# A change to a kernel

A Trainium2 kernel in raw Bass. Each change is traced through the code before it is run; then its result is given, and at the end why.

## The inputs

From the reference program:

~~~python
D_MODEL = 1024
BATCH = 1
SEQ = 1024
DEPTH = 2
N_HEADS = 8
HEAD_DIM = 64
ATT_WIDTH = N_HEADS * HEAD_DIM
POOL_GROUPS = 4
POOL_WIDTH = D_MODEL - ATT_WIDTH
POOL_GROUP_DIM = POOL_WIDTH // POOL_GROUPS
POOL_WINDOWS = (2, 4, 8, 16)
MIX_WIDTH = ATT_WIDTH + POOL_WIDTH
IN_WIDTH = 3 * ATT_WIDTH + POOL_WIDTH
DILATED_BRANCHES = ((128, 1), (512, 4), (2048, 16))
ROT_DIM = HEAD_DIM // 4
ROPE_THETA = 500000.0
N_EXPERT_GROUPS = 4
EXPERTS_PER_GROUP = 4
N_EXPERTS = N_EXPERT_GROUPS * EXPERTS_PER_GROUP
TOP_K_IN_GROUP = 2
D_EXPERT = D_MODEL // 4
RMS_EPS = 1e-6
NEG_INF = -1e30
kernel_name = "hybrid_dilated_attn_pool_hiermoe"
_drawn_inputs = setup_inputs
def setup_inputs(seed: int = 0) -> dict:
    key = jax.random.key(seed)
    ks = jax.random.split(key, 16)
    f32 = jnp.float32
    nrm = lambda k, shape: jax.random.normal(k, shape, dtype=f32)
    return {
        "x": nrm(ks[0], (BATCH, SEQ, D_MODEL)),
        "norm1_gain": 1.0 + 0.02 * nrm(ks[1], (DEPTH, D_MODEL)),
        "w_in": nrm(ks[2], (DEPTH, D_MODEL, IN_WIDTH)) * D_MODEL ** -0.5,
        "q_norm_gain": 1.0 + 0.02 * nrm(ks[3], (DEPTH, HEAD_DIM)),
        "k_norm_gain": 1.0 + 0.02 * nrm(ks[4], (DEPTH, HEAD_DIM)),
        "w_pool": nrm(ks[5], (DEPTH, POOL_GROUPS, POOL_GROUP_DIM, POOL_GROUP_DIM)) * POOL_GROUP_DIM ** -0.5,
        "pool_scale": 1.0 + 0.02 * nrm(ks[6], (DEPTH, POOL_WIDTH)),
        "w_out": nrm(ks[7], (DEPTH, MIX_WIDTH, D_MODEL)) * MIX_WIDTH ** -0.5,
        "norm2_gain": 1.0 + 0.02 * nrm(ks[8], (DEPTH, D_MODEL)),
        "w_group": nrm(ks[9], (DEPTH, D_MODEL, N_EXPERT_GROUPS)) * D_MODEL ** -0.5,
        "b_group": 0.01 * nrm(ks[10], (DEPTH, N_EXPERT_GROUPS)),
        "w_router": nrm(ks[11], (DEPTH, D_MODEL, N_EXPERTS)) * D_MODEL ** -0.5,
        "b_router": 0.01 * nrm(ks[12], (DEPTH, N_EXPERTS)),
        "w_gate": nrm(ks[13], (DEPTH, N_EXPERTS, D_MODEL, D_EXPERT)) * D_MODEL ** -0.5,
        "w_up": nrm(ks[14], (DEPTH, N_EXPERTS, D_MODEL, D_EXPERT)) * D_MODEL ** -0.5,
        "w_down": nrm(ks[15], (DEPTH, N_EXPERTS, D_EXPERT, D_MODEL)) * D_EXPERT ** -0.5,
    }
def setup_inputs(seed=0):
    import zlib
    import numpy as np
    out = dict(_drawn_inputs(seed))
    spreads = {}
    factors = {'q_norm_gain': 6.743, 'k_norm_gain': 8.0, 'b_group': 2.873, 'b_router': 4.261}
    for name, (base, spread) in spreads.items():
        noise = np.random.default_rng([zlib.crc32(name.encode()), seed]).standard_normal(out[name].shape)
        drawn = base * np.exp(spread * noise) if base else spread * noise
        out[name] = __import__('jax').numpy.asarray(drawn.astype(out[name].dtype))
    for name, factor in factors.items():
        out[name] = (out[name] * factor).astype(out[name].dtype)
    return out
~~~

## The kernel

This version passes the check below. Parts that the changes do not touch are left out, as marked.

~~~python
import math
from contextlib import ExitStack
import numpy as np
import concourse.bass as bass
from concourse import mybir
P = 128
DEPTH, SEQ, D = 2, 1024, 1024
HEADS, HD = 8, 64
ATT = HEADS * HD
NG, GD = 4, 128
POOL_WINDOWS = (2, 4, 8, 16)
BRANCHES = ((128, 1), (512, 4), (2048, 16))
ROT, THETA = HD // 4, 500000.0
EG, EPG = 4, 4
NE, FE = EG * EPG, 256
EPS = 1e-6
NEG = -1e30
T = SEQ // P
K = D // P
PAIRS = HEADS // 2
BLOCKS = (2 * SEQ - NE) // P + NE
# ... lines 22 to 34 left out
G1, G2, PSC = 0, K, 2 * K
ROWS_A = HEADS * T
GQK = 2 * K + NG
BIAS_R = GQK + 2 * HD
NPAR = BIAS_R + NR
RING = 3
SLOTS = 4
# ... lines 42 to 59 left out
    for at, table in zip((C_COS, C_SIN), both):
# ... lines 61 to 70 left out
def trunk(nc, x, norm1_gain, w_in, q_norm_gain, k_norm_gain, w_pool, pool_scale, w_out,
# ... lines 72 to 75 left out
    ds = bass.ds
    ctx = ExitStack()
    with ctx:
        def sb(name, shape, dt=f32):
            return ctx.enter_context(nc.sbuf_tensor(name, shape, dt))
        def sem(name):
# ... lines 82 to 87 stand in the diff
        AT_U = AT_V + T * ATT
        AT_K = AT_U + NG * (PAD + SEQ)
        AT_Q = AT_K + 4 * SEQ
        big_start = -(-nc.sbuf_base // 32) * 32
        big = sb("big", [P, AT_Q + 4 * SEQ])
        def part(name, at, size):
            return nc.alloc_sbuf_tensor_at(name, [P, size], f32r, offset=big_start + 4 * at)[:, :]
        W = big[:, 0:AT_V].rearrange("p (c k n) -> p c k n", c=4, k=K)
        v_r = big[:, AT_V:AT_U]
        uT = big[:, AT_U:AT_K].rearrange("p (g s) -> p g s", g=NG)
        kT_r = big[:, AT_K:AT_Q]
        qT_r = big[:, AT_Q:AT_Q + 4 * SEQ]
        arena_start = -(-nc.sbuf_base // 32) * 32
        AT_A = (arena_start - big_start) // 4
        A = sb("arena", [P, 8192])
# ... lines 103 to 105 left out
        par = sb("par", [P, NPAR])
# ... lines 107 to 111 left out
        block_e = sb("block_e", [P, 32], i32)
        start_i = sb("start_i", [P, NE + 1], i32)
        ps = ctx.enter_context(nc.psum_tensor("ps", [P, 8, 512], f32))
        qT = qT_r[:, :].rearrange("p (a s) -> p a s", a=PAIRS)
        kT = kT_r[:, :].rearrange("p (a s) -> p a s", a=PAIRS)
        attT, poolT = qT, kT
        v = v_r[:, :].rearrange("p (t c) -> p t c", t=T)
        u_flat = big[:, AT_U:AT_U + K * 512]
        gate_bits = A[:, 7680:7680 + 6 * T].bitcast(i32).rearrange("p (k c) -> p k c", k=3)
# ... lines 121 to 127 stand in the diff
        HALF_IN = K * 512 // 2
        w_o = [W[:, h, :, :] for h in range(2)]
        w_o_lo = [part(f"w_o_lo{h}", h * K * 512, K * 512) for h in range(2)]
        w_o_hi = [part(f"w_o_hi{h}", (2 + h) * K * 512, K * 512) for h in range(2)]
        cat_hi = [part(f"cat_hi{i}", AT_V + i * D, D).rearrange("p (k n) -> p k n", n=P) for i in range(2)]
        cat_lo = [part(f"cat_lo{i}", AT_V + (2 + i) * D, D).rearrange("p (k n) -> p k n", n=P) for i in range(2)]
        par_rows = kT_r[0:DEPTH * GQK, 0:P]
        AT_E, E_GU, E_ALL = AT_V // 2, K * 2 * FE, K * 2 * FE + 2 * D
# ... lines 136 to 140 left out
        def ring(at, size, n=2, inner=None):
# ... lines 142 to 155 left out
        att = kT_r.rearrange("p (a t c) -> p a t c", a=PAIRS, c=P)
        prT = ring(3072, SEQ, inner=P)
        pr = ring(5120, SEQ) + [A[:, 2048:3072]]
        xs2 = ring(2048, D)
        h2T = ring(4096, D, inner=P)
        in_row = A[:, 4096:5120].bitcast(f16).rearrange("p (c r) -> p c r", r=P)
        in_block = A[:, 5120:5376].bitcast(f16).rearrange("p (c b) -> p c b", b=32)
# ... lines 163 to 169 stand in the diff
        ident = cst[:, C_ID:C_ID + P]
        low = cst[:, C_LOW:C_LOW + P]
        ones = cst[:, C_ONE:C_ONE + P]
# ... lines 173 to 180 left out
        win_split = sem("win_split")
# ... lines 182 to 212 left out
        op_done = sem("op_done")
        x_upd = sem("x_upd")
        sd2 = sem("sd2")
        xs2_ready = sem("xs2_ready")
        xt2_done = sem("xt2_done")
        h2T_ready = sem("h2T_ready")
        rt_done = sem("rt_done")
        logits = sem("logits")
        ge_ready = sem("ge_ready")
        ge_exp = sem("ge_exp")
        dm_ready = sem("dm_ready")
        dm_exp = sem("dm_exp")
        onehots = sem("onehots")
        ranks = sem("ranks")
        located = sem("located")
        listed = sem("listed")
        rows_known = sem("rows_known")
        routed = sem("routed")
        gate_parts = sem("gate_parts")
        gates_listed = sem("gates_listed")
        y_whole = sem("y_whole")
        x_whole = sem("x_whole")
# ... lines 235 to 240 stand in the diff
        a_t_done = sem("a_t_done")
        aT_ready = sem("aT_ready")
        dn_done = sem("dn_done")
        y0_ready = sem("y0_ready")
        y1_ready = sem("y1_ready")
        rows_t = sem("rows_t")
        rows_in = sem("rows_in")
        s_passed = sem("s_passed")
        def upto(l, per_layer, n):
            return l * per_layer + n + BIAS
# ... lines 251 to 257 left out
        s_wout = [sem(f"s_wout{c}") for c in range(2)]
        s_wpool = sem("s_wpool")
        s_tok = [sem(f"s_tok{i}") for i in range(2)]
# ... lines 261 to 266 stand in the diff
        USES = [(BLOCKS + RING - 1 - i) // RING for i in range(RING)]
        class Chain:
            def __init__(self, eng, s):
                self.eng, self.s, self.n = eng, s, 0
            def link(self, ins):
                ins.then_inc(self.s, 1)
# ... lines 273 to 300 left out
        def first(t):
            return isinstance(t, int) and t == 0
        def last(t, n):
            return isinstance(t, int) and t == n - 1
        def spread(ap, n):
            return ap.unsqueeze(2).to_broadcast([ap.shape[0], ap.shape[1], n])
        places, at = {}, 6656
# ... lines 308 to 315 left out
        at = 0
# ... lines 317 to 322 left out
        def R(name, inner=None):
# ... lines 324 to 327 left out
        def _(sp):
            sp.sem_inc(w_loaded, BIAS)
            sp.dma_start(xr[:, 0, :], x[0, 0:P, :]).then_inc(s_x[0], 16)
# ... lines 331 to 334 left out
            def load_in(l, i, c):
                win = w_in[ds(l, 1), :, :].rearrange("a (k p) n -> p (a k) n", p=P)
                for g in range(2):
                    k = slice(g * K // 2, (g + 1) * K // 2)
                    sp.dma_start(raw_in[i][:, k, :], win[:, k, c * 512:(c + 1) * 512]).then_inc(s_win[i][g], 16)
            load_in(0, 1, 2)
            sp.dma_start(cst[:, C_ID + P:C_ALL], consts[:, C_ID + P:C_ALL]).then_inc(s_cst, 16)
            for l in range(DEPTH):
                for src, at, n in ((q_norm_gain, GQK, HD), (k_norm_gain, GQK + HD, HD), (b_group, BIAS_R, EG),
                                   (b_router, BIAS_R + EG, NE)):
                    sp.dma_start(par_all[:, l, at:at + n], src[l, :].partition_broadcast(P)).then_inc(s_par, 16)
            sp.wait_ge(s_ms, 2)
            with sp.Fori(0, DEPTH) as l:
                wout = w_out[ds(l, 1), :, :].rearrange("a (k p) n -> p (a k) n", p=P)
# ... lines 349 to 354 stand in the diff
                    .then_inc(s_wpool, 16)
                with sp.If(l > 0):
                    sp.wait_ge(x_whole, upto(l, 1, 0))
                    sp.sem_inc(s_passed, 1)
                    for t in range(2):
                        sp.dma_start(xr[:, t, :], out[t * P:(t + 1) * P, :]).then_inc(s_again[t], 16)
# ... lines 361 to 363 left out
                    for i in range(RING):
                        sp.wait_ge(s_xg[i], l * (16 * USES[i]))
                        sp.sem_inc(s_passed, 1)
                    sp.wait_ge(s_add, upto_added(l, 0))
                    sp.sem_inc(s_passed, 1)
                    for t in range(2, T):
                        sp.dma_start(xr[:, t, :], out[t * P:(t + 1) * P, :]).then_inc(s_again[t], 16)
                    for t in range(2, T):
                        sp.wait_ge(s_again[t], l * 16)
                        sp.sem_inc(x_ready, 1)
# ... lines 374 to 379 stand in the diff
                    sp.dma_start(w_o[h], wout[:, :, h * 512:(h + 1) * 512]).then_inc(s_wout[h], 16)
                def load_expert(e, slot):
                    at = e + l * NE
                    for w, c in ((w_gate, 0), (w_up, FE)):
                        sp.dma_start(w_gu[slot][:, :, c:c + FE],
                                     w.rearrange("l e (k p) f -> p (l e) k f", p=P)[:, ds(at, 1), :, :]
                                     .rearrange("p a k f -> p (a k) f")).then_inc(s_w[slot], 16)
                    sp.dma_start(w_dn[slot],
                                 w_down.rearrange("l e (k p) f -> p (l e) k f", p=P)[:, ds(at, 1), :, :]
                                 .rearrange("p a k f -> p (a k) f")).then_inc(s_w[slot], 16)
                def report(slot, use):
# ... lines 391 to 402 stand in the diff
                report(0, 0)
                sp.wait_ge(routed, upto(l, 1, 1))
                sp.sem_inc(s_passed, 1)
                with sp.Fori(1, NE // SLOTS) as g:
                    for i in range(SLOTS):
                        e, slot = g * SLOTS + i, (i + 2) % SLOTS
                        ended = sp.value_load(start_i[0:1, ds(e - SLOTS + 1, 1)], min_val=0, max_val=BLOCKS)
                        sp.wait_ge(dn_done, upto(l, BLOCKS, ended))
# ... lines 411 to 416 stand in the diff
            nc.gpsimd.memset(st[:, 159:160], EPS).then_inc(s_ms, 1)
            nc.gpsimd.memset(start_i[:, :], BLOCKS).then_inc(s_ms, 1)
# ... lines 419 to 424 left out
            pool.dma_start(xr[:, 1, :], x[0, P:2 * P, :]).then_inc(s_x[1], 16)
            pool.wait_ge(s_win[1][1], 16)
            for t in range(2, T):
                pool.dma_start(xr[:, t, :], x[0, t * P:(t + 1) * P, :]).then_inc(s_x[t], 16)
# ... lines 429 to 438 left out
            with pool.Fori(0, DEPTH) as l:
# ... lines 440 to 448 left out
                def pool_group(g):
# ... lines 450 to 463 left out
                    ins = nc.gpsimd.tensor_tensor(out=u[:, PAD:], in0=src[:, PAD:], in1=u[:, PAD:],
# ... lines 465 to 487 left out
                def load_rows(j, slot, m):
                    if not first(j):
                        pool.wait_ge(xtm_done, upto(l, BLOCKS, j - RING + 1))
                        pool.wait_ge(s_xg[slot], l * (16 * USES[slot]) + 16 * m)
                        pool.sem_inc(s_passed, 1)
# ... lines 493 to 495 left out
                def add_rows(j):
                    pool.wait_ge(y_whole, upto(l, BLOCKS, j + 1))
                    pool.sem_inc(s_passed, 1)
                    pool.indirect_dma_start(
                        out=out, out_offset=bass.IndirectOffsetOnAxis(ap=row_dst[:, j:j + 1], axis=0),
                        in_=y[j % RING], in_offset=None, compute_op=ALU.add).then_inc(s_add, 16)
                pool.wait_ge(s_base, (l + 1) * (16 * T))
                pool.sem_inc(s_passed, 1)
                for j in range(BLOCKS):
                    load_rows(j, j % RING, j // RING)
# ... lines 506 to 509 left out
            pool.wait_ge(s_add, upto_added(DEPTH, 0))
        @block.scalar
# ... lines 512 to 518 stand in the diff
            for g in range(2):
                k = slice(g * K // 2, (g + 1) * K // 2)
                a_.dma_start(raw_in[0][:, k, :], w_in[0, :, 0:512].rearrange("(k p) n -> p k n", p=P)[:, k, :])\
# ... lines 522 to 524 left out
            def square_x(l, t, par_):
# ... lines 526 to 530 left out
                sc.activation(st[:, 2 + par_:3 + par_], st[:, par_:par_ + 1], ACT.Sqrt,
                              bias=eps, scale=1.0 / D).then_inc(sd1, 1)
            def in_high(l, i):
                raw = raw_in[i].rearrange("p k n -> p (k n)")
                for g in range(2):
                    c = slice(g * HALF_IN, (g + 1) * HALF_IN)
                    a_.wait_ge(s_win[i][g], l * 16 + 16)
                    sc.activation(w_in_hi[i % 2][:, c], raw[:, c], ACT.Copy).then_inc(win_top, 1)
            def first_gain(l):
                sc.activation(par[:, G1:G1 + K], par_flat[:, ds(l * NPAR + G1, K)], ACT.Copy).then_inc(gain_in, 1)
# ... lines 541 to 550 left out
            with a_.Fori(0, DEPTH) as l:
# ... lines 552 to 641 left out
                def store_tokens(t, par_):
                    a_.wait_ge(xs2_ready, upto(l, T, t + 1))
                    a_.dma_start(token_rows[ds(t * P, P), :], xs2[par_]).then_inc(s_tok[par_], 16)
                    a_.dma_start(out[ds(t * P, P), :], xr[:, t, :]).then_inc(s_base, 16)
                def cat_high(t, par_):
                    if not first(t):
                        a_.wait_ge(op_done, upto(l, T, t - 1))
                    sc.activation(cat_hi[par_][:, 0:4, :], attT[:, :, ds(t * P, P)], ACT.Copy)
                    sc.activation(cat_hi[par_][:, 4:8, :], poolT[:, :, ds(t * P, P)], ACT.Copy).then_inc(cat_top, 1)
# ... lines 651 to 654 left out
                def out_act(t, par_, m):
# ... lines 656 to 660 left out
                    ch.link(sc.activation(junk2, xr[:, t, :], ACT.Square, accum_out=st[:, par_:par_ + 1]))
                    sc.activation(st[:, 2 + par_:3 + par_], st[:, par_:par_ + 1], ACT.Sqrt,
                                      bias=eps, scale=1.0 / D).then_inc(sd2, 1)
                steps(a_, T, out_act, ch)
                store_tokens(T - 1, (T - 1) % 2)
                a_.wait_ge(ge_ready, upto(l, 1, 1))
# ... lines 667 to 673 stand in the diff
                    sc.activation(y[slot][:, 512:1024], ps[:, 5, :], ACT.Copy).then_inc(y1_ready, 1)
                    a_.wait_ge(y0_ready, upto(l, BLOCKS, t + 1))
                    a_.wait_ge(y1_ready, upto(l, BLOCKS, t + 1))
                    if not first(t):
# ... lines 678 to 685 stand in the diff
                    sc.activation(aT, ps[:, 3, 0:FE].rearrange("p (k c) -> p k c", c=P), ACT.Copy).then_inc(aT_ready, 1)
                def maybe_down(t, slot, m):
# ... lines 688 to 693 stand in the diff
                    with a_.Else():
                        a_.sem_inc(y1_ready, 1)
                        a_.sem_inc(y_whole, 1)
                def maybe_act(t, slot, m):
                    with a_.If(used > t):
                        moe_act(t, slot, m)
                    with a_.Else():
# ... lines 701 to 713 stand in the diff
                    in_high(l + 1, 1)
        @block.vector
        def _(dve):
            ve = nc.vector
# ... lines 718 to 724 stand in the diff
                ch.link(ve.tensor_scalar(tmp, ss, scale, EPS, ALU.mult, ALU.add))
                ch.link(ve.reciprocal(r, sd))
                ch.link(ve.tensor_tensor(out=tmp, in0=tmp, in1=r, op=ALU.mult))
                ch.link(ve.tensor_tensor(out=tmp, in0=tmp, in1=r, op=ALU.mult))
                ch.link(ve.tensor_scalar(tmp, tmp, -0.5, 1.5, ALU.mult, ALU.add))
                ch.link(ve.tensor_tensor(out=r, in0=tmp, in1=r, op=ALU.mult))
            def times_gain(dst, gain, banks, waited):
                for h in range(2):
                    ins = ve.tensor_tensor(out=dst[:, 4 * h:4 * h + 4, :],
                                           in0=ps[:, banks + h, :].rearrange("p (a c) -> p a c", c=P),
                                           in1=spread(gain[:, 4 * h:4 * h + 4], P), op=ALU.mult)
                ins.then_inc(waited, 1)
            def norm_x(l, t, par_):
# ... lines 738 to 741 left out
                ve.tensor_scalar(xs, xr[:, t, :], r, None, ALU.mult).then_inc(xs_ready, 1)
            def norm_x_again(l, t):
                dve.wait_ge(xt_done, upto(l, 2 * T, T + t))
                dve.sem_inc(s_passed, 1)
                ch.link(ve.tensor_copy(st[:, 7:8], st[:, ds(128 + t, 1)]))
                ve.tensor_scalar(xs, xr[:, t, :], st[:, 7:8], None, ALU.mult).then_inc(xs_ready, 1)
            def gain1(l, n, par_):
                dve.wait_ge(xt_done, upto(l, 2 * T, n + 1))
                hi, lo = hT_hi[par_], hT_lo[par_]
                for h in range(2):
                    ins = ve.tensor_tensor(out=hi[:, 4 * h:4 * h + 4, :],
# ... lines 753 to 755 left out
                for k in range(K):
                    ins = ve.scalar_tensor_tensor(out=lo[:, k, :], in0=ps[:, k // 4, (k % 4) * P:(k % 4 + 1) * P],
# ... lines 758 to 760 left out
            def in_low(l, i, halves=range(2)):
                raw = raw_in[i].rearrange("p k n -> p (k n)")
                for g in halves:
                    c = slice(g * HALF_IN, (g + 1) * HALF_IN)
                    dve.wait_ge(win_top, upto(l, 8, 2 * i + g + 1))
                    ve.tensor_tensor(out=w_in_lo[i % 2][:, c], in0=raw[:, c],
                                     in1=w_in_hi[i % 2][:, c].bitcast(f32), op=ALU.subtract).then_inc(win_split, 1)
# ... lines 768 to 827 left out
            with dve.Fori(0, DEPTH) as l:
# ... lines 829 to 845 left out
                def mask(m):
                    n, i, b = m % 16, m % T, m % 2
                    nk = (i + 1) * P
                    if m >= 3:
                        j = m - 3
                        if j % T >= 4:
                            dve.wait_ge(pt1_done, upto(l, 8 * PAIRS, 4 * (j // T) + j % T - 3))
                        else:
                            dve.wait_ge(pt0_done, upto(l, ROWS_A, j + 1))
                    dve.wait_ge(s_done, upto(l, ROWS_A, m + 1))
                    dve.sem_inc(s_passed, 1)
                    ve.tensor_tensor_reduce(
                        out=pr[m % 3][:, 0:nk], in0=ps[:, 2 * b:2 * b + 2, :].rearrange("p a c -> p (a c)")[:, 0:nk],
                        in1=cst[:, C_MASK + SEQ - nk:C_MASK + SEQ], scale=-1.0, scalar=3.0e38, op0=ALU.add,
                        op1=ALU.min, accum_out=st[:, 64 + n:65 + n]).then_inc(sm_ready, 1)
                def half_evac(m):
                    i, b = m % T, m % 2
                    dve.wait_ge(pt1_done, upto(l, 8 * PAIRS, 4 * (m // T) + i - 3))
                    if m >= 2:
                        dve.wait_ge(pv_done, upto(l, ROWS_A, m - 1))
                    ve.tensor_copy(prT[b][:, 4:i + 1, :], ps[:, 5, 0:(i - 3) * P]
                                   .rearrange("p (a c) -> p a c", c=P)).then_inc(pt1_ev, 1)
                def over_sum(hd):
                    p, a = hd // 2, hd % 2
                    den, r = st[:, 80 + T * a:80 + T * (a + 1)], st[:, 112 + T * a:112 + T * (a + 1)]
                    dve.wait_ge(p_ready, upto(l, ROWS_A, T * hd + T))
                    ch.link(ve.reciprocal(r, den))
                    dve.wait_ge(pv_done, upto(l, ROWS_A, T * hd + T))
                    ve.tensor_tensor(out=att[:, p, :, HD * a:HD * (a + 1)],
                                     in0=ps[:, 6 + a, :].rearrange("p (t c) -> p t c", c=HD),
                                     in1=spread(r, HD), op=ALU.mult).then_inc(o_ev, 1)
                ch.restart()
                mask(0)
# ... lines 879 to 888 stand in the diff
                        q_and_k_low(p, 1, 2 * p + 1)
                    if n == 11 and p < PAIRS - 1:
                        q_and_k_low(p + 1, 0, 2 * p + 2)
                over_sum(HEADS - 1)
                for n in range(2 * NG):
                    g, h = n // 2, n % 2
                    dve.wait_ge(pm_done, upto(l, 2 * NG, n + 1))
                    ve.tensor_scalar(poolT[:, g, 512 * h:512 * h + 512], ps[:, n % 4, :],
                                         par[:, PSC + g:PSC + g + 1], None, ALU.mult).then_inc(poolT_ready, 1)
                ch.restart()
                def add_bias(t, par_):
                    dve.wait_ge(rt_done, upto(l, T, t + 1))
                    ve.tensor_tensor(out=R("lg", NR)[:, ds(t, 1), :],
                                         in0=ps[:, 6 + par_, 0:NR].unsqueeze(1),
# ... lines 903 to 909 stand in the diff
                        ins = ve.tensor_tensor(out=cat_lo[par_][:, c:c + 4, :], in0=src[:, :, ds(t * P, P)],
# ... lines 911 to 916 stand in the diff
                    if not first(t):
                        gain2(t - 1, 1 - par_)
                    dve.wait_ge(op_done, upto(l, T, t + 1))
                    ve.tensor_tensor(out=xr[:, t, :], in0=ps[:, 2 * par_:2 * par_ + 2, :].rearrange("p a c -> p (a c)"),
                                         in1=xr[:, t, :], op=ALU.add).then_inc(x_upd, 1)
                    dve.wait_ge(sd2, upto(l, T, t + 1))
# ... lines 923 to 929 stand in the diff
                gain2(T - 1, (T - 1) % 2)
                add_bias(T - 1, (T - 1) % 2)
# ... lines 932 to 934 left out
                dsc = desc.unsqueeze(1).to_broadcast([P, T, 4])
# ... lines 936 to 978 left out
                big = R("tmp")[:, 0:NE * T].rearrange("p (e t) -> p e t", t=T)
                tt(big, spread(R("cnt"), T), cst[:, C_THR:C_THR + T].unsqueeze(1).to_broadcast([P, NE, T]), ALU.is_gt)
                ch.link(ve.tensor_reduce(R("te"), big, AX.X, ALU.add))
                big = R("tmp")[:, 0:NE * NE].rearrange("p (e f) -> p e f", f=NE)
# ... lines 983 to 1006 left out
                dve.wait_ge(listed, upto(l, 1, 1))
                ve.tensor_scalar(row_tok[:, :], ps[:, 2, 0:32], -1.0, 0.0, ALU.add, ALU.max).then_inc(rows_known, 1)
                ch.link(ve.tensor_copy(start_i[:, 0:NE], R("start")))
                ch.link(ve.tensor_tensor(out=start_i[:, NE:NE + 1], in0=R("start")[:, NE - 1:NE],
                                         in1=R("te")[:, NE - 1:NE], op=ALU.add))
                big = R("tmp3").rearrange("p (j e) -> p j e", e=NE)
                tt(big, cst[:, C_JJ:C_JJ + 32].unsqueeze(2).to_broadcast([P, 32, NE]),
                   R("start").unsqueeze(1).to_broadcast([P, 32, NE]), ALU.is_ge)
                ch.link(ve.tensor_reduce(R("bef"), big, AX.X, ALU.add))
# ... lines 1016 to 1021 stand in the diff
                ve.tensor_scalar(gate_bits[:, 0, :], bits, 0x7FF, None, ALU.bitwise_and)
                ve.tensor_scalar(gate_bits[:, 1, :], bits, 11, 0x7FF, ALU.logical_shift_right, ALU.bitwise_and)
# ... lines 1024 to 1027 left out
                for k in range(3):
                    ins = ve.tensor_tensor(out=in_gate[:, :, k, :], in0=R("tmp3", 32), in1=spread(parts[:, k, :], 32),
                                           op=ALU.mult)
                ins.then_inc(gate_parts, 1)
                ch.link(ve.tensor_scalar(R("spare"), ps[:, 2, 0:32], 0.0, None, ALU.is_equal))
                tt(R("spare"), R("spare"), cst[:, C_SPARE:C_SPARE + 32], ALU.mult)
                ch.link(ve.scalar_tensor_tensor(out=row_dst[:, :], in0=ps[:, 2, 0:32], scalar=-1.0, in1=R("spare"),
# ... lines 1035 to 1042 stand in the diff
                    ve.tensor_copy(y[slot][:, 0:512], ps[:, 4, :]).then_inc(y0_ready, 1)
                rows_evac(0)
                dve.wait_ge(gates_listed, upto(l, 1, 1))
                ch.link(ve.tensor_copy(list_bits[:, :, :].rearrange("p k b -> p (k b)"), ps[:, 7, 0:96]))
                ch.link(ve.scalar_tensor_tensor(out=list_bits[:, 1, :], in0=list_bits[:, 2, :], scalar=11,
# ... lines 1048 to 1060 stand in the diff
                    with dve.If(used > t):
                        y_evac(t, slot, m)
                        dve.wait_ge(a_ready, upto(l, BLOCKS, t + 1))
                        if not last(t, BLOCKS):
                            dve.wait_ge(xgT_ready, upto(l, BLOCKS, t + 2))
                        dve.wait_ge(y0_ready, upto(l, BLOCKS, t + 1))
                        dve.sem_inc(s_passed, 1)
                    with dve.Else():
                        dve.sem_inc(y0_ready, 1)
                def maybe_dve(t, slot, m):
                    with dve.If(used > t):
                        moe_dve(t, slot, m)
                    with dve.Else():
# ... lines 1074 to 1084 stand in the diff
                    in_low(l + 1, 1)
                    norm_x(l + 1, 1, 1)
                    gain1(l + 1, 1, 1)
                    dve.wait_ge(params, upto(l + 1, 1, 1))
                    norm_qk(l + 1, 0, 0, 0)
                ch.restart()
        @block.tensor
# ... lines 1092 to 1098 stand in the diff
            te.transpose(ps[:, 7, 0:DEPTH * GQK], par_rows, ident[0:DEPTH * GQK, 0:DEPTH * GQK]).then_inc(rows_t, 1)
            def transposes(bank, srcs):
                for i, src in enumerate(srcs):
                    ins = te.transpose(ps[:, bank + i // 4, (i % 4) * P:(i % 4 + 1) * P], src, ident)
                return ins
            def cols(ap, n):
                return [ap[:, i * P:(i + 1) * P] for i in range(n)]
            with pe.Fori(0, DEPTH) as l:
# ... lines 1107 to 1109 left out
                def z(par_, i, split):
                    hi = w_in_hi[i].rearrange("p (k n) -> p k n", k=K)
                    lo = w_in_lo[i].rearrange("p (k n) -> p k n", k=K)
                    for k in range(K):
                        if split is not None and k % (K // 2) == 0:
                            pe.wait_ge(win_split, upto(l, 8, 2 * split + k // (K // 2) + 1))
                        for n, (a, b) in enumerate(((hT_hi, hi), (hT_hi, lo), (hT_lo, hi))):
                            ins = te.matmul(ps[:, 2 + 2 * par_ + i, :], a[par_][:, k, :], b[:, k, :],
                                            start=k == 0 and n == 0, stop=k == K - 1 and n == 2)
                    ins.then_inc(z_done, 1)
# ... lines 1120 to 1157 left out
                def scores(m):
# ... lines 1159 to 1164 left out
                    for c in range(0, nk, 512):
# ... lines 1166 to 1168 left out
                        ins = te.matmul(ps[:, 2 * b + c // 512, 0:w], q_parts[a][:, i * P:(i + 1) * P],
# ... lines 1170 to 1180 left out
                def probs_v(m):
# ... lines 1182 to 1187 left out
                    for j in range(i + 1):
                        ins = te.matmul(ps[:, 6 + hd % 2, i * HD:(i + 1) * HD], prT[b][:, j, :],
# ... lines 1190 to 1221 left out
                def project(par_, h):
                    hi = w_o_hi[h].rearrange("p (k n) -> p k n", k=K)
                    lo = w_o_lo[h].rearrange("p (k n) -> p k n", k=K)
                    for k in range(K):
                        for n, (a, b) in enumerate(((cat_hi, hi), (cat_hi, lo), (cat_lo, hi))):
                            ins = te.matmul(ps[:, 2 * par_ + h, :], a[par_][:, k, :], b[:, k, :],
# ... lines 1228 to 1234 left out
                def router(t, par_):
                    pe.wait_ge(h2T_ready, upto(l, T, t + 1))
                    for k in range(K):
                        ins = te.matmul(ps[:, 6 + par_, 0:P], h2T[par_][:, k, :],
# ... lines 1239 to 1263 left out
                te.matmul(ps[:, 1, 0:T * NE], ones, R("M"), start=True, stop=True).then_inc(ranks, 1)
                for k in range(2):
                    pe.wait_ge(located, upto(l, 2, k + 1))
                    for c in range(k * T, (k + 1) * T):
                        ins = te.matmul(ps[:, 2, 0:32], in_row[:, c, :], in_block[:, c, :],
                                        start=c == 0, stop=c == 2 * T - 1)
                ins.then_inc(listed, 1)
                def xtm(t, slot, m):
                    pe.wait_ge(s_xg[slot], l * (16 * USES[slot]) + 16 * (m + 1))
                    if first(t):
                        pe.wait_ge(routed, upto(l, 1, 1))
                    else:
                        pe.wait_ge(xgT_ready, upto(l, BLOCKS, t))
                    transposes(0, cols(xg[slot], K)).then_inc(xtm_done, 1)
                def weights(t):
# ... lines 1279 to 1289 stand in the diff
                    if not first(t):
                        pe.wait_ge(y0_ready, upto(l, BLOCKS, t))
                        pe.wait_ge(y1_ready, upto(l, BLOCKS, t))
                    pe.sem_inc(s_passed, 1)
                    at = weights(t)
                    for h in range(2):
                        for k in range(2):
                            ins = te.matmul(ps[:, 4 + h, :], aT[:, k, :], big[:, ds(at + (E_GU + k * D + 512 * h), 512)],
# ... lines 1298 to 1315 stand in the diff
                        down(t - 1)
                    pe.wait_ge(a_ready, upto(l, BLOCKS, t + 1))
                    transposes(3, cols(act, 2)).then_inc(a_t_done, 1)
                def maybe_down(t):
                    with pe.If(used > t):
                        down(t)
                        if not last(t, BLOCKS):
                            pe.wait_ge(xtm_done, upto(l, BLOCKS, t + 2))
                        pe.wait_ge(dn_done, upto(l, BLOCKS, t + 1))
                        pe.sem_inc(s_passed, 1)
                    with pe.Else():
                        pe.sem_inc(dn_done, 1)
                def maybe_pe(t, slot, m):
                    with pe.If(used > t):
# ... lines 1330 to 1335 stand in the diff
                        pe.sem_inc(a_t_done, 1)
                steps(pe, BLOCKS, moe_pe, ring=RING, sure=SURE, maybe=maybe_pe)
                maybe_down(BLOCKS - 1)
_INS = ["x", "norm1_gain", "w_in", "q_norm_gain", "k_norm_gain", "w_pool", "pool_scale", "w_out", "norm2_gain",
# ... lines 1340 to 1352 left out
~~~

## The check

Each version is built for the chip and then run in the instruction-level simulator with its race detector on. The run must end, and the outputs must be finite and agree with the reference within bounds. A version can fail by a data race, a semaphore race, a deadlock, NaN or inf, wrong values, a read of memory that it has not written, or a refusal by the build. The simulator fills memory that was never written with NaN and refuses most reads of bytes that still belong to an earlier tile.

## Change 1, to the kernel above

~~~diff
--- before.py
+++ after.py
@@ -82,6 +82,7 @@
             return ctx.enter_context(nc.semaphore(name))
         ctx.enter_context(nc.allow_non_contiguous_dma(reason="small parameters, once"))
         token_rows = nc.dram_tensor("token_rows", (SEQ, D), f32, kind="Internal").ap()
+        xr_start = -(-nc.sbuf_base // 32) * 32
         xr = sb("x_res", [P, T, D])
         PAD = 16
         AT_V = 4 * K * 512
@@ -121,7 +122,7 @@
         list_bits = A[:, 7744:7840].bitcast(i32).rearrange("p (k b) -> p k b", k=3)
         list_gate = A[:, 7840:7872]
         row_dst = A[:, 7872:7904].bitcast(i32)
-        raw_in = [W[:, 1, :, :], W[:, 3, :, :], kT_r.rearrange("p (k n) -> p k n", k=K),
+        raw_in = [u_flat.rearrange("p (k n) -> p k n", k=K), W[:, 3, :, :], kT_r.rearrange("p (k n) -> p k n", k=K),
                   u_flat.rearrange("p (k n) -> p k n", k=K)]
         w_in_hi = [part(f"w_in_hi{i}", 2 * i * K * 512, K * 512) for i in range(2)]
         w_in_lo = [part(f"w_in_lo{i}", (2 * i + 1) * K * 512, K * 512) for i in range(2)]
@@ -163,7 +164,13 @@
         in_gate = A[:, 5376:6144].bitcast(f16).rearrange("p (c k b) -> p c k b", k=3, b=32)
         junk2 = A[:, 6144:6656].bitcast(bf16)
         xg = [xr[:, 2 + i, :] for i in range(RING)]
-        xgT = A[:, 3072:4096].rearrange("p (k n) -> p k n", n=P)
+        xgT_hi = nc.alloc_sbuf_tensor_at("xgT_hi", [P, D], f32r, offset=xr_start)[:, :].rearrange("p (k n) -> p k n", n=P)
+        xgT_lo = nc.alloc_sbuf_tensor_at("xgT_lo", [P, D], f32r, offset=xr_start + 4 * D)[:, :].rearrange("p (k n) -> p k n", n=P)
+        HALF_GU = K * 2 * FE // 2
+        gu_hi = [part(f"gu_hi{i}", at, HALF_GU) for i, at in enumerate((0, 2 * HALF_GU, AT_A))]
+        gu_lo = [part(f"gu_lo{i}", at + HALF_GU, HALF_GU) for i, at in enumerate((0, 2 * HALF_GU, AT_A))]
+        gain2_row = A[:, 0:D]
+        experts = big[:, :]
         sg, act = A[:, 4096:4352], A[:, 4352:4608]
         aT = A[:, 4608:4864].rearrange("p (k n) -> p k n", n=P)
         y = [xr[:, 2 + RING + i, :] for i in range(RING)]
@@ -235,6 +242,10 @@
         w_loaded = sem("w_loaded")
         xtm_done = sem("xtm_done")
         xgT_ready = sem("xgT_ready")
+        xg_top = sem("xg_top")
+        gu_top = sem("gu_top")
+        gu_split = sem("gu_split")
+        gu_half = sem("gu_half")
         gu_done = sem("gu_done")
         silu_done = sem("silu_done")
         a_ready = sem("a_ready")
@@ -261,6 +272,7 @@
         s_w = [sem(f"s_w{i}") for i in range(SLOTS)]
         s_xg = [sem(f"s_xg{i}") for i in range(RING)]
         s_base, s_add = sem("s_base"), sem("s_add")
+        s_gain2 = sem("s_gain2")
         s_again = [sem(f"s_again{t}") for t in range(T)]
         s_ms = sem("s_ms")
         s_dve, s_act, s_pool = sem("s_dve"), sem("s_act"), sem("s_pool")
@@ -349,6 +361,7 @@
                 with sp.If(l > 0):
                     used = sp.value_load(start_i[0:1, NE:NE + 1], min_val=2 * SEQ // P, max_val=BLOCKS)
                     sp.wait_ge(dn_done, upto(l, BLOCKS, used - BLOCKS))
+                    sp.wait_ge(gu_split, upto(l, 2 * BLOCKS, 0))
                     load_in(l, 1, 2)
                 sp.wait_ge(pm_done, upto(l, 2 * NG, 0))
                 sp.dma_start(wpool[:, :, :], w_pool[ds(l, 1), :, :, :].rearrange("a g c e -> c (a g) e"))\
@@ -374,6 +387,7 @@
                 sp.wait_ge(rows_t, 1)
                 sp.wait_ge(x_ready, upto(l, T, T))
                 load_in(l, 2, 1)
+                sp.wait_ge(win_split, upto(l, 8, 2))
                 load_in(l, 3, 3)
                 sp.wait_ge(z_done, upto(l, 4 * T, 4 * T - 1))
                 for h in range(2):
@@ -391,12 +405,12 @@
                     sp.wait_ge(s_w[slot], l * (48 * (NE // SLOTS)) + 48 * (use + 1))
                     sp.sem_inc(w_loaded, 1)
                 sp.wait_ge(pm_done, upto(l, 2 * NG, 2 * NG))
+                sp.dma_start(gain2_row, norm2_gain[ds(l, 1), :].to_broadcast([P, D])).then_inc(s_gain2, 16)
                 sp.wait_ge(cat_ready, upto(l, T, T))
                 load_expert(0, 2)
                 load_expert(1, 3)
                 report(2, 0)
                 sp.wait_ge(op_done, upto(l, T, T))
-                load_in((l + 1) % DEPTH, 0, 0)
                 load_expert(2, 0)
                 report(3, 0)
                 load_expert(3, 1)
@@ -411,6 +425,10 @@
                         load_expert(e, slot)
                         report((slot - 1) % SLOTS, g if i else g - 1)
                 report(1, NE // SLOTS - 1)
+                with sp.If(l < DEPTH - 1):
+                    ended = sp.value_load(start_i[0:1, NE - 3:NE - 2], min_val=0, max_val=BLOCKS)
+                    sp.wait_ge(dn_done, upto(l, BLOCKS, ended))
+                    load_in((l + 1) % DEPTH, 0, 0)
         @block.gpsimd
         def _(pool):
             ch = Chain(pool, s_pool)
@@ -512,7 +530,7 @@
         def _(a_):
             sc = nc.scalar
             for s in (params, q_high_in, k_high_in, win_top, gain_in, sd1, sqz_done, sdz, cat_top, v_copied, u_copied, t_evac, p_ready, pt0_ev, at_ev, sd2,
-                      ge_exp, dm_exp, silu_done, aT_ready, y1_ready, y_whole, x_whole):
+                      ge_exp, dm_exp, silu_done, aT_ready, y1_ready, y_whole, x_whole, xg_top, gu_top):
                 a_.sem_inc(s, BIAS)
             for s in s_tok:
                 a_.sem_inc(s, 1)
@@ -667,7 +685,17 @@
                 sc.activation(R("ee"), R("ge"), ACT.Exp).then_inc(ge_exp, 1)
                 a_.wait_ge(dm_ready, upto(l, 1, 1))
                 sc.activation(R("e2"), R("dm"), ACT.Exp).then_inc(dm_exp, 1)
-                in_high(l + 1, 0)
+                def gu_high(t, slot, h):
+                    e = a_.value_load(block_e[0:1, ds(t, 1)], min_val=0, max_val=NE - 1)
+                    a_.wait_ge(w_loaded, upto(l, NE, e + 1))
+                    a_.sem_inc(s_passed, 1)
+                    at = ((e + 2) % SLOTS) * E_ALL + AT_E
+                    sc.activation(gu_hi[(2 * slot + h) % 3], experts[:, ds(at + h * HALF_GU, HALF_GU)],
+                                  ACT.Copy).then_inc(gu_top, 1)
+                def rows_high(t):
+                    a_.wait_ge(xtm_done, upto(l, BLOCKS, t + 1))
+                    sc.activation(xgT_hi, ps[:, 0:2, :].rearrange("p a (k n) -> p (a k) n", n=P), ACT.Copy)\
+                        .then_inc(xg_top, 1)
                 def moe_down(t, slot, m):
                     a_.wait_ge(dn_done, upto(l, BLOCKS, t + 1))
                     a_.wait_ge(y_whole, upto(l, BLOCKS, t + 2 - RING))
@@ -678,8 +706,16 @@
                         a_.wait_ge(s_add, upto_added(l, t))
                     a_.sem_inc(y_whole, 1)
                 def moe_act(t, slot, m):
+                    if not last(t, BLOCKS):
+                        gu_high(t + 1, (slot + 1) % RING, 0)
+                        a_.wait_ge(gu_half, upto(l, BLOCKS, t + 1))
+                        a_.sem_inc(s_passed, 1)
+                        gu_high(t + 1, (slot + 1) % RING, 1)
                     a_.wait_ge(gu_done, upto(l, BLOCKS, t + 1))
                     sc.activation(sg, ps[:, 2, 0:FE], ACT.Silu).then_inc(silu_done, 1)
+                    if not last(t, BLOCKS):
+                        a_.wait_ge(xgT_ready, upto(l, BLOCKS, t + 1))
+                        rows_high(t + 1)
                     if not first(t):
                         moe_down(t - 1, *before(slot, m))
                     a_.wait_ge(a_t_done, upto(l, BLOCKS, t + 1))
@@ -688,6 +724,9 @@
                     with a_.If(used > t):
                         a_.wait_ge(silu_done, upto(l, BLOCKS, t + 1))
                         a_.wait_ge(aT_ready, upto(l, BLOCKS, t + 1))
+                        if not last(t, BLOCKS):
+                            a_.wait_ge(gu_split, upto(l, 2 * BLOCKS, 2 * t + 4))
+                            a_.wait_ge(xg_top, upto(l, BLOCKS, t + 2))
                         moe_down(t, slot, m)
                         a_.wait_ge(s_add, upto_added(l, t + 1))
                         a_.sem_inc(x_whole, 1)
@@ -701,13 +740,25 @@
                         maybe_down(t - 1, *before(slot, m))
                         a_.sem_inc(silu_done, 1)
                         a_.sem_inc(aT_ready, 1)
+                        if not last(t, BLOCKS):
+                            a_.sem_inc(gu_top, 2)
+                            a_.sem_inc(xg_top, 1)
                 a_.wait_ge(routed, upto(l, 1, 1))
                 a_.sem_inc(s_passed, 1)
                 used = a_.value_load(start_i[0:1, NE:NE + 1], min_val=2 * SEQ // P, max_val=BLOCKS)
+                for h in range(2):
+                    gu_high(0, 0, h)
+                for i in range(2):
+                    a_.wait_ge(s_tok[i], (l + 1) * (16 * (T // 2)) + 1)
+                    a_.sem_inc(s_passed, 1)
+                a_.wait_ge(s_base, (l + 1) * (16 * T))
+                a_.sem_inc(s_passed, 1)
+                rows_high(0)
                 steps(a_, BLOCKS, moe_act, ring=RING, sure=SURE, maybe=maybe_act)
                 maybe_down(BLOCKS - 1, (BLOCKS - 1) % RING, (BLOCKS - 1) // RING)
                 with a_.If(l < DEPTH - 1):
                     ch.restart()
+                    in_high(l + 1, 0)
                     sc.activation(st[:, 158:159], eps, ACT.Sqrt)
                     square_x(l + 1, 0, 0)
                     first_gain(l + 1)
@@ -718,7 +769,7 @@
             ch = Chain(dve, s_dve)
             for s in (staged, win_split, xs_ready, hT_ready, var_ready, zqk_free, qk_ready, sm_ready, pt1_ev, o_ev,
                       poolT_ready, cat_ready, x_upd, xs2_ready, h2T_ready, logits, ge_ready, dm_ready, onehots, located, rows_known, routed,
-                      xgT_ready, a_ready, y0_ready, gate_parts):
+                      xgT_ready, a_ready, y0_ready, gate_parts, gu_split):
                 dve.sem_inc(s, BIAS)
             ch.link(ve.memset(wr_all[:, DEPTH * K * NR:], 0.0))
             def rsqrt(ss, sd, r, tmp, scale):
@@ -879,10 +930,10 @@
                 mask(1)
                 for m in range(ROWS_A):
                     p, n = m // 16, m % 16
+                    if m + 2 < ROWS_A:
+                        mask(m + 2)
                     if m % T >= 4:
                         half_evac(m)
-                    if m + 2 < ROWS_A:
-                        mask(m + 2)
                     if m >= T and m % T == 1:
                         over_sum(m // T - 1)
                     if n == 3:
@@ -903,7 +954,7 @@
                                          in1=par[:, BIAS_R:BIAS_R + NR].unsqueeze(1), op=ALU.add).then_inc(logits, 1)
                 def gain2(t, par_):
                     dve.wait_ge(xt2_done, upto(l, T, t + 1))
-                    times_gain(h2T[par_], par[:, G2:G2 + K], 4, h2T_ready)
+                    ve.tensor_copy(h2T[par_], ps[:, 4:6, :].rearrange("p a (k n) -> p (a k) n", n=P)).then_inc(h2T_ready, 1)
                 def cat_low(t, par_):
                     dve.wait_ge(cat_top, upto(l, T, t + 1))
                     for c, src in ((0, attT), (4, poolT)):
@@ -911,6 +962,7 @@
                                                in1=cat_hi[par_][:, c:c + 4, :].bitcast(f32), op=ALU.subtract)
                     ins.then_inc(cat_ready, 1)
                 cat_low(0, 0)
+                dve.wait_ge(s_gain2, l * 16 + 16)
                 def out_dve(t, par_, m):
                     if not last(t, T):
                         cat_low(t + 1, 1 - par_)
@@ -923,7 +975,8 @@
                     r = st[:, 8 + par_:9 + par_]
                     rsqrt(st[:, par_:par_ + 1], st[:, 2 + par_:3 + par_], r, st[:, 6:7], 1.0 / D)
                     dve.wait_ge(s_tok[par_], l * (16 * (T // 2)) + 16 * m + 1)
-                    ve.tensor_scalar(xs2[par_], xr[:, t, :], r, None, ALU.mult).then_inc(xs2_ready, 1)
+                    ve.scalar_tensor_tensor(out=xs2[par_], in0=xr[:, t, :], scalar=r, in1=gain2_row,
+                                            op0=ALU.mult, op1=ALU.mult).then_inc(xs2_ready, 1)
                     if not first(t):
                         add_bias(t - 1, 1 - par_)
                 steps(dve, T, out_dve, ch)
@@ -1016,6 +1069,16 @@
                 ve.tensor_scalar(block_e[:, :], R("bef"), -1.0, None, ALU.add).then_inc(routed, 1)
                 dve.wait_ge(routed, upto(l, 1, 1))
                 dve.sem_inc(s_passed, 1)
+                def gu_low(t, slot, h):
+                    dve.wait_ge(gu_top, upto(l, 2 * BLOCKS, 2 * t + h + 1))
+                    dve.sem_inc(s_passed, 1)
+                    e = dve.value_load(block_e[0:1, ds(t, 1)], min_val=0, max_val=NE - 1)
+                    at = ((e + 2) % SLOTS) * E_ALL + AT_E
+                    i = (2 * slot + h) % 3
+                    ve.tensor_tensor(out=gu_lo[i], in0=experts[:, ds(at + h * HALF_GU, HALF_GU)],
+                                     in1=gu_hi[i].bitcast(f32), op=ALU.subtract).then_inc(gu_split, 1)
+                for h in range(2):
+                    gu_low(0, 0, h)
                 dve.wait_ge(s_base, (l + 1) * (16 * T))
                 dve.sem_inc(s_passed, 1)
                 bits = gate_w[:, :, :].rearrange("p k t -> p (k t)").bitcast(i32)
@@ -1035,8 +1098,9 @@
                                                 op0=ALU.add, op1=ALU.add))
                 used = dve.value_load(start_i[0:1, NE:NE + 1], min_val=2 * SEQ // P, max_val=BLOCKS)
                 def rows_evac(t):
-                    dve.wait_ge(xtm_done, upto(l, BLOCKS, t + 1))
-                    times_gain(xgT, par[:, G2:G2 + K], 0, xgT_ready)
+                    dve.wait_ge(xg_top, upto(l, BLOCKS, t + 1))
+                    ve.tensor_tensor(out=xgT_lo, in0=ps[:, 0:2, :].rearrange("p a (k n) -> p (a k) n", n=P),
+                                     in1=xgT_hi.bitcast(f32), op=ALU.subtract).then_inc(xgT_ready, 1)
                 def y_evac(t, slot, m):
                     dve.wait_ge(dn_done, upto(l, BLOCKS, t + 1))
                     dve.wait_ge(y_whole, upto(l, BLOCKS, t + 2 - RING))
@@ -1048,13 +1112,15 @@
                                                 in1=list_bits[:, 1, :], op0=ALU.logical_shift_left, op1=ALU.bitwise_or))
                 ch.link(ve.scalar_tensor_tensor(out=list_gate[:, :].bitcast(i32), in0=list_bits[:, 1, :], scalar=11,
                                                 in1=list_bits[:, 0, :], op0=ALU.logical_shift_left, op1=ALU.bitwise_or))
-                in_low(l + 1, 0)
                 def moe_dve(t, slot, m):
                     if not last(t, BLOCKS):
-                        rows_evac(t + 1)
+                        for h in range(2):
+                            gu_low(t + 1, (slot + 1) % RING, h)
                     dve.wait_ge(silu_done, upto(l, BLOCKS, t + 1))
                     ve.scalar_tensor_tensor(out=act, in0=ps[:, 2, FE:2 * FE], scalar=list_gate[:, ds(t, 1)], in1=sg,
                                             op0=ALU.mult, op1=ALU.mult).then_inc(a_ready, 1)
+                    if not last(t, BLOCKS):
+                        rows_evac(t + 1)
                     if not first(t):
                         y_evac(t - 1, *before(slot, m))
                 def maybe_evac(t, slot, m):
@@ -1074,11 +1140,13 @@
                         maybe_evac(t - 1, *before(slot, m))
                         if not last(t, BLOCKS):
                             dve.sem_inc(xgT_ready, 1)
+                            dve.sem_inc(gu_split, 2)
                         dve.sem_inc(a_ready, 1)
                 steps(dve, BLOCKS, moe_dve, ring=RING, sure=SURE, maybe=maybe_dve)
                 maybe_evac(BLOCKS - 1, (BLOCKS - 1) % RING, (BLOCKS - 1) // RING)
                 ch.restart()
                 with dve.If(l < DEPTH - 1):
+                    in_low(l + 1, 0)
                     norm_x(l + 1, 0, 0)
                     dve.wait_ge(gain_in, upto(l + 1, 1, 1))
                     gain1(l + 1, 0, 0)
@@ -1092,7 +1160,7 @@
         def _(pe):
             te = nc.tensor
             for s in (xt_done, z_done, tqk_done, s_done, pt0_done, pt1_done, pv_done, at_done, pm_done,
-                      op_done, xt2_done, rt_done, ranks, listed, gates_listed, xtm_done, gu_done, a_t_done, dn_done):
+                      op_done, xt2_done, rt_done, ranks, listed, gates_listed, xtm_done, gu_done, gu_half, a_t_done, dn_done):
                 pe.sem_inc(s, BIAS)
             pe.wait_ge(s_id, 16)
             pe.wait_ge(s_rows, 3 * 16)
@@ -1279,11 +1347,18 @@
                     e = pe.value_load(block_e[0:1, ds(t, 1)], min_val=0, max_val=NE - 1)
                     pe.wait_ge(w_loaded, upto(l, NE, e + 1))
                     return ((e + 2) % SLOTS) * E_ALL + AT_E
-                def gate_up(t):
-                    at = weights(t)
+                def gate_up(t, slot):
                     for k in range(K):
-                        ins = te.matmul(ps[:, 2, :], xgT[:, k, :], big[:, ds(at + k * 2 * FE, 2 * FE)],
-                                        start=k == 0, stop=k == K - 1)
+                        h = k // (K // 2)
+                        if k % (K // 2) == 0:
+                            pe.wait_ge(gu_split, upto(l, 2 * BLOCKS, 2 * t + h + 1))
+                        c = slice(k % (K // 2) * 2 * FE, (k % (K // 2) + 1) * 2 * FE)
+                        hi, lo = gu_hi[(2 * slot + h) % 3][:, c], gu_lo[(2 * slot + h) % 3][:, c]
+                        for n, (a, b) in enumerate(((xgT_hi, hi), (xgT_hi, lo), (xgT_lo, hi))):
+                            ins = te.matmul(ps[:, 2, :], a[:, k, :], b, start=k == 0 and n == 0,
+                                            stop=k == K - 1 and n == 2)
+                        if k == K // 2 - 1:
+                            ins.then_inc(gu_half, 1)
                     ins.then_inc(gu_done, 1)
                 def down(t):
                     pe.wait_ge(aT_ready, upto(l, BLOCKS, t + 1))
@@ -1298,18 +1373,22 @@
                                             start=k == 0, stop=k == 1)
                     ins.then_inc(dn_done, 1)
                 xtm(0, 0, 0)
-                pe.wait_ge(gate_parts, upto(l, 1, 1))
-                for c in range(2 * T):
-                    ins = te.matmul(ps[:, 7, 0:96], in_row[:, c, :], in_gate[:, c, :, :].rearrange("p k b -> p (k b)"),
-                                    start=c == 0, stop=c == 2 * T - 1)
-                ins.then_inc(gates_listed, 1)
                 used = pe.value_load(start_i[0:1, NE:NE + 1], min_val=2 * SEQ // P, max_val=BLOCKS)
+                def list_gates():
+                    pe.wait_ge(gate_parts, upto(l, 1, 1))
+                    for c in range(2 * T):
+                        ins = te.matmul(ps[:, 7, 0:96], in_row[:, c, :],
+                                        in_gate[:, c, :, :].rearrange("p k b -> p (k b)"),
+                                        start=c == 0, stop=c == 2 * T - 1)
+                    ins.then_inc(gates_listed, 1)
                 def moe_pe(t, slot, m):
                     pe.wait_ge(xgT_ready, upto(l, BLOCKS, t + 1))
                     if not first(t):
                         pe.wait_ge(a_ready, upto(l, BLOCKS, t))
                     pe.sem_inc(s_passed, 1)
-                    gate_up(t)
+                    gate_up(t, slot)
+                    if first(t):
+                        list_gates()
                     if not last(t, BLOCKS):
                         xtm(t + 1, *after(slot, m))
                     if not first(t):
@@ -1330,6 +1409,7 @@
                         moe_pe(t, slot, m)
                     with pe.Else():
                         maybe_down(t - 1)
+                        pe.sem_inc(gu_half, 1)
                         pe.sem_inc(gu_done, 1)
                         if not last(t, BLOCKS):
                             pe.sem_inc(xtm_done, 1)
~~~

### Trace

1. The hunks in order.
   - `xr_start` records the offset of `xr`.
   - `raw_in[0]` moves from `W[:, 1]` to `u_flat`.
   - `xgT` is replaced by `xgT_hi` and `xgT_lo` over `xr` tiles 0 and 1. `gu_hi`/`gu_lo` get three buffers, and `gain2_row` is `A[:, 0:1024]`.
   - New semaphores are `xg_top`, `gu_top`, `gu_split`, `gu_half` and `s_gain2`.
   - SP gains waits on `gu_split` and `win_split`, loads the gain row, and moves the next layer's `load_in(…, 0, 0)` to the end.
   - ACT gains `gu_high` and `rows_high`, and `in_high(l + 1, 0)` moves. BIAS is added for the new semaphores.
   - DVE swaps `mask(m + 2)` and `half_evac(m)`, folds the gain into `xs2`, gains `gu_low`, and `rows_evac` reads after ACT.
   - PE's `gate_up` does three products per k, and the gate listing moves after `gate_up(0)`. Else arms gain increments.

2. Layout of `big`. AT_V = 16384, AT_U = 20480, AT_K = 20480 + 4*1040 = 24640, AT_Q = 28736, end 32832. AT_E = 8192 and E_ALL = 6144, so the slots are 8192..14336, 14336..20480, 20480..26624 and 26624..32768. HALF_GU = 2048. Buffer 0 (hi, lo) is 0..4096, buffer 1 is 4096..8192, and buffer 2 is `A[:, 0:4096]`. Buffers 0 and 1 lie below every expert slot. They cover `w_o` halves, read last by `project`; `routed` follows all of `op_done`, so `gu_high(0, …)` is late enough.

3. Does the buffer rotation protect reuse? The index is (2*slot + h) % 3, which equals (2t + h) % 3 because 6 is divisible by 3. For t = 0: 0, 1. For t = 1: 2, 0. For t = 2: 1, 2. For t = 3: 0, 1. `gu_high(t+1, …, 0)` takes the buffer of block t-1's second half, and ACT passed `gu_done` for t-1 in its previous trip. `gu_high(t+1, …, 1)` takes block t's first half, guarded by `gu_half` at t + 1. `gu_low` follows `gu_top`. Else arms add 2 to `gu_top` and `gu_split` and 1 to `gu_half` and `xg_top`, matching the bodies.

4. `raw_in[0]` and `raw_in[3]` now share `u_flat`. Load 3 waits `win_split` at 2, which is both halves of `in_low(l, 0)`, and those follow `win_top` of the same halves. For the next layer, `u_flat` 20480..24576 lies in slot 2, holding experts 0, 4, 8 and 12. `start_i[NE-3]` is the start of expert 13, so `dn_done` at that count means that expert 12 is finished. This is sound.

5. `xgT_hi` over `xr` tile 0: `rows_high(0)` waits `s_base` for all T stores and both `s_tok`, so the stores have read the tile. `rows_high(t+1)` waits `gu_done` for t and `xgT_ready` at t + 1, so PE has read the old rows and DVE has read hi. DVE writes lo only after `xg_top`, and PSUM banks 0 and 1 pass ACT, then DVE, then PE's next `xtm`. Both have full order.

6. Is the swapped mask order safe? `mask(m + 2)` now needs `s_done` at m + 3 before `half_evac(m)` is given. `pr[(m+2)%3]` is guarded by the transposes of m - 1. Whether PE issues `scores(m + 2)` before it needs `pt1_ev` of m stands in PE's left-out lines, so this stays open.

7. `gain2_row` is loaded after `pm_done` at 2*NG, and DVE waits `s_gain2` at l*16 + 16. `scalar_tensor_tensor` has its two SBUF tensors on partition 0. The gain moves into the token rows, so router and experts both see it once. The values agree.

8. The moved gate listing. Earlier PE ran these matmuls before `gate_up(0)`, so `gu_done` also implied that they had finished. Now `moe_pe(0)` runs `gate_up(t, slot)`, whose last matmul does `ins.then_inc(gu_done, 1)`, and only then `list_gates()`. That reads `in_row[:, c, :]` for c = 0..15, in `A[:, 4096:5120]`. Each c covers 128 f16, or 64 fp32 columns, so c = 0..3 are `A[:, 4096:4352]`.

9. Who writes those columns? `sg, act = A[:, 4096:4352], A[:, 4352:4608]`. In `moe_act(0)` ACT does `a_.wait_ge(gu_done, upto(l, BLOCKS, t + 1))` and then `sc.activation(sg, ps[:, 2, 0:FE], ACT.Silu)`. That wait is met by the matmul before the listing.

10. Could another wait on ACT order it? Before the Silu, ACT waits `w_loaded`, `gu_half` and `gu_done`. `gu_half` comes from k = 3 of `gate_up(0)`, also earlier than the listing. `gates_listed` is waited by DVE only. DVE's next products that ACT awaits are `xgT_ready` at 1 + 1 or `a_t_done`, all after the Silu. `xgT_ready` at 1 precedes the listing. So nothing orders ACT's write of `sg` after PE's reads of `in_row[:, 0:4, :]`. The Trainium skill (the architecture page) states that engines run in parallel and synchronise only through semaphores, so PE's queue order does not hold ACT.

11. `act` does not have this fault: DVE writes it after its `gates_listed` wait. `aT` at 4608 is written after `a_t_done`, which needs `a_ready`, hence also after the listing. Only `sg` is exposed.

12. A second suspicion: `gu_high(1, 1, 0)` writes buffer 2, `A[:, 0:2048]`, with no wait on DVE's gate work. DVE still reads `R("tmp3", 32)`, `R("te")` and `R("spare")` in that phase. The left-out lines restart at `at = 0` when placing R regions, so an overlap is possible but not shown.

13. Weighing. Step 10 is a write after read with no semaphore path between two engines, met in layer 0 at block 0 on every schedule. It is certain in the happens-before sense, whatever the timing. Steps 6 and 12 rest on left-out lines; a deadlock from step 6 would come earlier in the run, but nothing printed shows it. The forecast is a data race on `A[:, 4096:4352]` between ACT's Silu output and the gate-listing matmuls.

Verdict before the run: it fails with a data race (chance of passing: 10 in 100).

### Result

The version failed with a data race.

~~~text
RaceCondition: Single-core race (core 0)
WRITE(arena) without proper synchronization with prior op READ(arena) which is PE instruction #2364, but this WRITE is only synchronized with PE instructions through #2363.
Prior Instruction I-9125 :  PE Matmult wait:S[gate_parts]>=R[PE_tmp_9040] out=[dt.float32@ps_set+3584:[[4096, 128], [1, 96]]] in=[dt.float16@arena_set+10752:[[16384, 128], [1, 96]], dt.float16@arena_set+8192:[[16384, 128], [1, 128]]] start_tensor_calc=True stop_tensor_calc=False tile_size=(128, 128) tile_position=(0, 0) 
Current Instruction I-2340 : ACT Activation wait:S[gu_done]>=R[Activation_tmp_2273] out=[dt.float32@arena_set+4096:[[8192, 128], [1, 256]]] in=[dt.float32@ps_set+1024:[[4096, 128], [1, 256]], 0, 1, 0] func=ActivationFunctionType.Silu  update:S[silu_done]++1
~~~

## Trying a fix

Steps 8 to 10 found it: I-2340 is the Silu writing `sg` at arena+4096, held only by `gu_done`; I-9125 is a listing matmul reading `in_row` at f16 offset 8192, the same bytes. ACT must wait for `gates_listed`; this keeps the listing moved.

~~~diff
--- before.py
+++ after.py
@@ -713,4 +713,6 @@
                         gu_high(t + 1, (slot + 1) % RING, 1)
                     a_.wait_ge(gu_done, upto(l, BLOCKS, t + 1))
+                    if first(t):
+                        a_.wait_ge(gates_listed, upto(l, 1, 1))
                     sc.activation(sg, ps[:, 2, 0:FE], ACT.Silu).then_inc(silu_done, 1)
                     if not last(t, BLOCKS):
~~~

The last listing matmul raises `gates_listed`, so the wait orders every read of `in_row` before the first Silu of each layer. No cycle arises: PE's listing needs `gate_parts`, which DVE gives before `rows_evac(0)` and so before `gate_up(0)`. `gates_listed` already carries BIAS and rises once per layer. The remaining risk is a later fault that the first one hid, in the unused-block arms or the layer boundary. Chance of passing: 77 in 100.

The patched version passed the check.

The run confirms that the wait on `gates_listed` removes the race and exposes no other fault; the patched version was not run on a chip. The patch cures the fault and keeps the listing behind `gate_up(0)`. It gives up the overlap of the first Silu in each layer with the listing. Issuing the listing before the last `gate_up(0)` matmul would let `gu_done` cover it, which no run tested.

## Why change 1 failed

The deciding rule is that the increment on a PE matmul covers that matmul and the PE matmuls before it, never later ones. The message's count of synchronised PE instructions shows it, and the Trainium skill's TensorE page fits: matmuls complete in program order. Before the change the listing stood ahead of `gate_up(0)`, so `gu_done` covered it. A chip is exposed too: an early Silu would corrupt the listed gates.

The trace in hindsight. Steps 8 to 10 decided it, with the right pair, columns and engines. Step 10 has false words: "DVE's next products that ACT awaits are `xgT_ready` at 1 + 1 or `a_t_done`". `a_t_done` is raised by PE's `transposes(3, cols(act, 2))`, and in trip 0 ACT awaits `xgT_ready` at t + 1 = 1, which precedes the listing, as the step itself says later. The conclusion stands, since both waits follow the Silu. Step 12 also lists `R("te")` among the reads that could collide, but every printed read of it stands before `routed` is raised, which ACT awaits before any `gu_high`. Step 1 says that BIAS is added for the new semaphores; `s_gain2` gets none, and DVE's wait for it at `l * 16 + 16` counts none.

Step 6 (the order of PE's left-out `scores` and `half_evac`) and step 12 (the left-out placement of the R regions) stayed open. The patched version keeps both pieces of code and passes, so in the simulator neither is a fault; no chip run shows it.

To carry over. When work on one engine is moved behind an instruction whose increment others wait for, list the buffers that the moved work reads or writes, and check every conflicting access to the same bytes, through an alias too, and in PSUM any access to the same bank and quadrant, that another engine makes after that wait. Here `sg` shared columns with `in_row`, and only the old issue order had protected them.
